# A change to a kernel

A Trainium2 kernel in raw Bass. Each change is traced through the code before it is run; then its result is given, and at the end why.

## The inputs

From the reference program:

~~~python
D_MODEL = 1024
BATCH = 1
SEQ = 1024
DEPTH = 1
HEAD_DIM = 64
N_HEADS = 8
N_KV_HEADS = 2
GQA_GROUP = N_HEADS // N_KV_HEADS
ATTN_WIDTH = N_HEADS * HEAD_DIM
KV_WIDTH = N_KV_HEADS * HEAD_DIM
POOL_WIDTH = D_MODEL // 2
POOL_WINDOWS = (2, 4, 8, 16)
N_POOL_GROUPS = len(POOL_WINDOWS)
POOL_GROUP_DIM = POOL_WIDTH // N_POOL_GROUPS
MAX_POOL_WINDOW = max(POOL_WINDOWS)
IN_WIDTH = ATTN_WIDTH + 2 * KV_WIDTH + POOL_WIDTH
MIX_WIDTH = ATTN_WIDTH + POOL_WIDTH
WINDOW = 128
BLOCK = 128
ROT_DIM = HEAD_DIM // 4
ROPE_THETA = 500000.0
D_FF = 4 * D_MODEL
N_MOD = 6
EPS = 1e-6
MAX_START = 1024
kernel_name = "hybrid_swa_sink_pool_adaln_block"
_drawn_inputs = setup_inputs
def setup_inputs(seed: int = 0) -> dict:
    key = jax.random.key(seed)
    ks = jax.random.split(key, 20)
    f32 = jnp.float32
    nrm = lambda k, shape, s: jax.random.normal(k, shape, f32) * s
    x = nrm(ks[0], (BATCH, SEQ, D_MODEL), 1.0)
    c = nrm(ks[1], (BATCH, D_MODEL), 1.0)
    start = jax.random.randint(ks[2], (BATCH, 1), 0, MAX_START, dtype=jnp.int32)
    positions = (start + jnp.arange(SEQ, dtype=jnp.int32)[None, :]).astype(jnp.int32)
    return {
        "x": x,
        "c": c,
        "positions": positions,
        "w_ada": nrm(ks[3], (DEPTH, D_MODEL, N_MOD * D_MODEL), 0.5 * D_MODEL ** -0.5),
        "b_ada": nrm(ks[4], (DEPTH, N_MOD * D_MODEL), 0.01),
        "norm1_g": 1.0 + nrm(ks[5], (DEPTH, D_MODEL), 0.05),
        "w_in": nrm(ks[6], (DEPTH, D_MODEL, IN_WIDTH), D_MODEL ** -0.5),
        "q_norm_g": 1.0 + nrm(ks[7], (DEPTH, HEAD_DIM), 0.05),
        "k_norm_g": 1.0 + nrm(ks[8], (DEPTH, HEAD_DIM), 0.05),
        "attn_sinks": nrm(ks[9], (DEPTH, N_HEADS), 0.5),
        "pool_w": nrm(ks[10], (DEPTH, N_POOL_GROUPS, POOL_GROUP_DIM, POOL_GROUP_DIM), POOL_GROUP_DIM ** -0.5),
        "pool_scale": 1.0 + nrm(ks[11], (DEPTH, POOL_WIDTH), 0.1),
        "w_o": nrm(ks[12], (DEPTH, MIX_WIDTH, D_MODEL), MIX_WIDTH ** -0.5),
        "norm2_g": 1.0 + nrm(ks[13], (DEPTH, D_MODEL), 0.05),
        "w_mlp_in": nrm(ks[14], (DEPTH, D_MODEL, D_FF), D_MODEL ** -0.5),
        "w_mlp_out": nrm(ks[15], (DEPTH, D_FF, D_MODEL), D_FF ** -0.5),
    }
def setup_inputs(seed=0):
    import zlib
    import numpy as np
    out = dict(_drawn_inputs(seed))
    spreads = {}
    factors = {'b_ada': 3.505,
     'norm1_g': 5.162,
     'q_norm_g': 8.0,
     'k_norm_g': 8.0,
     'attn_sinks': 200.0,
     'pool_scale': 2.726,
     'norm2_g': 7.256}
    for name, (base, spread) in spreads.items():
        noise = np.random.default_rng([zlib.crc32(name.encode()), seed]).standard_normal(out[name].shape)
        drawn = base * np.exp(spread * noise) if base else spread * noise
        out[name] = __import__('jax').numpy.asarray(drawn.astype(out[name].dtype))
    for name, factor in factors.items():
        out[name] = (out[name] * factor).astype(out[name].dtype)
    return out
~~~

## The kernel

This version passes the check below. Parts that the changes do not touch are left out, as marked.

~~~python
from contextlib import ExitStack
import concourse.bass as bass
import numpy as np
from concourse import mybir
P = 128
F32 = mybir.dt.float32
F32R = mybir.dt.float32r
BF16 = mybir.dt.bfloat16
I32 = mybir.dt.int32
ALU = mybir.AluOpType
ACT = mybir.ActivationFunctionType
AX_X = mybir.AxisListType.X
# ... lines 13 to 33 left out
def build(nc, x, c, positions, w_ada, b_ada, norm1_g, w_in, q_norm_g, k_norm_g, attn_sinks,
          pool_w, pool_scale, w_o, norm2_g, w_mlp_in, w_mlp_out, out):
    S, D = x.shape[1], x.shape[2]
# ... lines 37 to 45 left out
    NT = S // P
# ... lines 47 to 62 left out
    with ExitStack() as ctx:
# ... lines 64 to 144 left out
        w1op = over("w1_operands", [P, 9, 2, NK, P], AT_R, F32R)
        w1sum = over("w1_sums", [P, 3, NK, P], AT_R + 68 * KB)
        actq_a = over("act_quads_a", [P, 4, HS], AT_R + 60 * KB)
        actq_b = over("act_quads_b", [P, 3, HS], AT_R + 74 * KB)
        upt = over("up_temps", [P, 4, HS], AT_SLOTS + 24 * KB)
        OPS2, RAWS2 = 7, 5
        op2_at = (AT_R, AT_R + 8 * KB, AT_R + 36 * KB, AT_R + 44 * KB, AT_R + 16 * KB, AT_R + 24 * KB, AT_R + 52 * KB)
        op2 = [over(f"down_operands{j}", [P, 2, 2, HS], at, F32R) for j, at in enumerate(op2_at)]
        raw2_at = (AT_RAW, AT_RAW + 8 * KB, AT_SLOTS, AT_SLOTS + 8 * KB, AT_SLOTS + 16 * KB)
        raw2 = [over(f"down_raw{j}", [P, 4, HS], at) for j, at in enumerate(raw2_at)]
        chain = over("w2_sums", [P, NBLK, HS], AT_H)
        yR = over("y_first", [P, 4, HS], AT_H + 32 * KB)
        yU = over("y_second", [P, 4, HS], AT_H + 40 * KB)
        xq = over("x2_quads", [P, 2, 4, HS], AT_H + 48 * KB)
        ytmp = over("y_temps", [P, 2, HS], AT_ACC)
        sb("all_places", [P, 204 * KB // 4])
        act_scr = nc.dram_tensor("act_scratch", [7, NBLK, P, HS], F32, kind="Internal").ap()
        x2_scr = nc.dram_tensor("x2_scratch", [NT, P, D], F32, kind="Internal").ap()
        psum = ctx.enter_context(nc.psum_tensor("psum", [P, 8, 512], F32))
        windows = psum[:, 1:3, 0:2 * BAND].rearrange("p b (g s) -> p b g s", s=BAND)
        def bank(j):
            return psum[:, j, :]
        def banks(j):
            return psum[:, j:j + 2, :].rearrange("p b n -> p (b n)")
        stream = [("sh1", k) for k in range(KD)]
        stream += [("sc1", k) for k in range(KD)]
        stream += [("wu", k) for k in range(KD // 2)]
        stream += [("wqkv", k) for k in range(KD)]
        EARLY = len(stream)
        WIDE = RING + NT
        for job in ("sh2", "sc2", "g1"):
            stream += [(job, k) for k in range(KD)]
        stream += [("wo", k) for k in range(KD)]
        stream += [("x", k) for k in range(KD)]
        stream += [("w1", 0), ("w1", 1), ("w1", 2), ("w1", 3)]
        place = {piece: n for n, piece in enumerate(stream)}
# ... lines 181 to 187 stand in the diff
        def buffer_of(n):
            if n < EARLY:
                return n % WIDE, n // WIDE + 1, n - WIDE
            m = n - EARLY
            return m % RING, EARLY_USE + m // RING + 1, n - RING
        def piece_at(n):
            s = buffer_of(n)[0]
            return raw[:, s, :] if s < RING else slots[:, s - RING, :]
        raw_in = [sem(f"raw_in{s}") for s in range(WIDE)]
        c_in, rows_in, params_in = sem("c_in"), sem("rows_in"), sem("params_in")
        x_in = [sem("x_in0"), sem("x_in1")]
        ident_made = sem("ident_made")
        rows_turned = sem("rows_turned")
        cols_ready = sem("cols_ready")
        exp_c = sem("exp_c")
        angles_ready = sem("angles_ready")
        trig_ready = sem("trig_ready")
        consts_made = sem("consts_made")
        poolw_ready = sem("poolw_ready")
        posf_ready = sem("posf_ready")
        mask_ready = sem("mask_ready")
        mod_summed = sem("mod_summed")
        job_summed = sem("job_summed")
        g1_in = sem("g1_in")
        mod_turned = sem("mod_turned")
        sc1_turned = sem("sc1_turned")
        mod_taken = sem("mod_taken")
        a1_ready = sem("a1_ready")
        wu_hi, wu_lo = sem("wu_hi"), sem("wu_lo")
        wqkv_hi, wqkv_lo = sem("wqkv_hi"), sem("wqkv_lo")
        wo_hi = sem("wo_hi")
        wo_lo_pool, wo_lo_dve = sem("wo_lo_pool"), sem("wo_lo_dve")
        x_squared, x_root, x_scaled = sem("x_squared"), sem("x_root"), sem("x_scaled")
        x_turned = sem("x_turned")
        h_half, h_hi, h_lo = [sem("h_half0"), sem("h_half1")], sem("h_hi"), sem("h_lo")
        u_done, u_kept = sem("u_done"), sem("u_kept")
        band_done, pooled_kept, pout_done, pout_kept = sem("band_done"), sem("pooled_kept"), sem("pout_done"), sem("pout_kept")
        carry_added, carry_kept = sem("carry_added"), sem("carry_kept")
# ... lines 226 to 361 left out
        def wo_lo_made(eng, k):
            if k in WO_DVE:
                eng.wait_ge(wo_lo_dve, WO_DVE.index(k) + 1)
            else:
                eng.wait_ge(wo_lo_pool, WO_POOL.index(k) + 1)
# ... lines 367 to 564 left out
        def _(act):
# ... lines 566 to 579 left out
            def scale_x(t):
                act.wait_ge(x_root, max(t, 1))
                nc.scalar.activation(xh[:, t % 2, :], xh[:, t % 2, :], ACT.Copy,
                                     scale=rx[:, t:t + 1]).then_inc(x_scaled, 1)
# ... lines 584 to 607 left out
            scale_x(0)
            scale_x(1)
# ... lines 610 to 621 left out
            def hi_pT(i, kv):
                act.wait_ge(p_turned, 2 * i + kv + 1)
                if i >= 1:
                    act.wait_ge(pv_done, 2 * i + kv - 1)
                for blk in range(1 if i == 0 else 2):
                    nc.scalar.copy(pTh[:, kv, blk, :, :].rearrange("p h q -> p (h q)"), bank(4 + blk)).then_inc(pT_hi, 1)
            def keep_attn(i, kv):
                act.wait_ge(pv_done, 2 * i + kv + 1)
                o = attn_bank(i, kv).rearrange("p (m e q) -> p m e q", e=2, q=P)
                dst = slots[:, i, :].rearrange("p (m q) -> p m q", q=P)
                for e in range(2):
                    ins = nc.scalar.copy(dst[64 * e:64 * e + 64, 2 * kv:2 * kv + 2, :], o[0:64, :, e, :])
                ins.then_inc(attn_kept, 1)
            def exps(i, kv):
                act.wait_ge(max_ready, 2 * i + kv + 1)
                w = P if i == 0 else 2 * P
                for h in range(G):
                    hh = kv * G + h
                    nc.scalar.activation(pr[:, kv, h, 0:w], pr[:, kv, h, 0:w], ACT.Exp,
                                         bias=negm[:, hh:hh + 1], scale=rq(i)[:, hh:hh + 1], accum_out=den[:, hh:hh + 1])
                nc.scalar.activation(es[:, kv * G:kv * G + G], earg[:, kv * G:kv * G + G], ACT.Exp).then_inc(exped, 1)
            def normalise(i, kv):
                act.wait_ge(den_ready, 2 * i + kv + 1)
                w = P if i == 0 else 2 * P
                for h in range(G):
                    ins = nc.scalar.activation(pr[:, kv, h, 0:w], pr[:, kv, h, 0:w], ACT.Copy,
                                               scale=rden[:, kv * G + h:kv * G + h + 1])
                ins.then_inc(normed, 1)
            def hi_qk(i):
                act.wait_ge(qk_turned, i + 1)
                if i >= 1:
                    act.wait_ge(scored, 2 * i)
                for e in range(2):
                    r = slice(64 * e, 64 * e + 64)
                    nc.scalar.copy(qT[r, :, :].rearrange("p (m e) q -> p m e q", e=2)[:, :, e, :],
                                   bank(1)[r, :].rearrange("p (m q) -> p m q", q=P))
                nc.scalar.copy(kT[:, :, 0, i % 2, :],
                               psum[:, 2, 0:NKV * P].rearrange("p (g n) -> p g n", g=NKV)).then_inc(qk_hi, 1)
# ... lines 660 to 662 left out
            def hi_wo(k):
                a = landed(act, ("wo", k))
                nc.scalar.copy(woh[:, k, :], a).then_inc(wo_hi, 1)
# ... lines 666 to 679 left out
            def square_q(t):
                act.wait_ge(q_done, t + 1)
                if t >= 1:
                    act.wait_ge(qk_sums, t)
                nc.scalar.activation(squares[:, 0:AW], bank(6), ACT.Square).then_inc(q_squared, 1)
# ... lines 685 to 693 left out
                               psum[:, 3, KVW:2 * KVW].rearrange("p (g d) -> p g d", g=NKV)).then_inc(v_hi, 1)
            def keep_pooled(t):
                act.wait_ge(band_done, t + 1)
                if t < 2:
                    act.wait_ge(x_squared, t + 3)
                nc.scalar.copy(pooledT[:, :].rearrange("p (b g s) -> p b g s", b=2, s=P),
                               windows[:, :, :, 0:P]).then_inc(pooled_kept, 1)
            def sines():
                act.wait_ge(angles_ready, 1)
                for j, at in ((1, 0), (2, 0), (0, ANG), (3, ANG)):
                    nc.scalar.activation(trig[:, :, j, :], ang[:, at:at + ANG].rearrange("p (t f) -> p t f", f=HALF),
                                         ACT.Sin).then_inc(trig_ready, 1)
            keep_u(0)
            hi_h(1, 0)
            hi_h(1, 1)
            square_x(2)
            square_q(0)
            square_kv(0)
            hi_v(0)
            sines()
            scale_x(2)
            keep_u(1)
            keep_pooled(0)
            hi_h(2, 0)
            hi_h(2, 1)
            square_q(1)
            keep_pout(0)
            square_x(3)
            square_kv(1)
            hi_v(1)
            hi_qk(0)
            scale_x(3)
            keep_u(2)
            keep_pooled(1)
            for t in range(2, NT):
                if 3 <= t and t + 1 < NT:
# ... lines 730 to 748 stand in the diff
                    hi_mix(0, 0)
                hi_pT(t - 2, 1)
                keep_attn(t - 2, 0)
# ... lines 752 to 762 stand in the diff
                    act.wait_ge(x2_turned, 2 * i)
                nc.scalar.activation(junk2, slots[:, i, :], ACT.Square,
                                     accum_out=ss2[:, i:i + 1]).then_inc(x2_squared, 1)
            def scale_x2(i):
                act.wait_ge(x2_root, i + 1)
                nc.scalar.activation(hx[:, :], slots[:, i, :], ACT.Copy, scale=r2[:, i:i + 1]).then_inc(x2_scaled, 1)
            def hi_h2(i, h):
                act.wait_ge(h2_half[h], i + 1)
                nc.scalar.copy(h2T[:, i, 0, 4 * h:4 * h + 4, :], h2F[:, i, 1, 4 * h:4 * h + 4, :]).then_inc(h2_hi, 1)
            def make_h2_half(i):
                act.wait_ge(x2_turned, 2 * i + 2)
                for j in range(4):
                    k = NK + j
                    ins = nc.scalar.activation(h2F[:, i, 1, k, :], x2T_bank(i, 1)[:, j * P:(j + 1) * P], ACT.Identity,
                                               bias=b2[:, k:k + 1], scale=a2[:, k:k + 1])
                ins.then_inc(h2_half[1], 1)
            def hi_head(b, quad):
                if (b, quad) == (0, "A21"):
                    act.wait_ge(wo_used, 2 * NT)
                landed(act, ("w1", 2 * b + int(quad[2]) - 1))
                nc.scalar.copy(head_op(b, quad)[:, 0, :, :], w1_quad(b, quad)).then_inc(head_hi, 1)
            def hi_t(x):
                if x == 2:
                    act.wait_ge(t4_made, 1)
                else:
                    act.wait_ge(t_made, 2 * NK)
                nc.scalar.copy(TH[:, x, :, :], TF[:, x, :, :]).then_inc(t_hi, 1)
            def hi_t3():
                act.wait_ge(t3_made, 1)
                nc.scalar.copy(h2T[:, NK:NT, 0, 0:NK, :], h2F[:, NK:NT, 1, 0:NK, :]).then_inc(t_hi, 1)
            def keep_head(b, c_):
                n, quad = head_out(b, c_), HEAD_QUAD[c_]
                act.wait_ge(head_done, head_sum(b, c_))
                if (b, c_) == (0, "C21"):
                    act.wait_ge(x2_gated, NT)
                if b == 1:
                    act.wait_ge(head_mixed, 4)
                    act.wait_ge(act_stored[QUADS.index(quad)], 16)
                nc.scalar.activation(act_quad(quad), bank(HEAD_BANK[b, c_]), ACT.Relu).then_inc(head_relu, 1)
                act.wait_ge(head_relu, n)
                nc.scalar.activation(act_quad(quad), act_quad(quad), ACT.Square).then_inc(head_kept, 1)
            keep_pout(NT - 1)
            hi_wo(2)
            hi_wo(3)
            hi_mix(0, 1)
            exps(NT - 2, 0)
            hi_wo(4)
            hi_qk(NT - 1)
            hi_wo(5)
            exps(NT - 2, 1)
            hi_wo(6)
            hi_pT(NT - 2, 0)
            hi_wo(7)
            hi_mix(1, 0)
            hi_mix(1, 1)
            keep_attn(NT - 2, 0)
            hi_pT(NT - 2, 1)
            square_x2(0)
            scale_x2(0)
            hi_mix(2, 0)
            keep_attn(NT - 2, 1)
            exps(NT - 1, 0)
            hi_mix(2, 1)
            hi_h2(0, 0)
            exps(NT - 1, 1)
            make_h2_half(0)
            hi_h2(0, 1)
            square_x2(1)
            scale_x2(1)
            hi_pT(NT - 1, 0)
            hi_mix(3, 0)
            hi_mix(3, 1)
            keep_attn(NT - 1, 0)
            hi_h2(1, 0)
            hi_pT(NT - 1, 1)
            square_x2(2)
            make_h2_half(1)
            hi_h2(1, 1)
            scale_x2(2)
            def hi_w1(b, name):
                quad = QUAD_OF[name]
# ... lines 844 to 900 left out
            for i in range(3, NT):
                if i + 1 < NT:
                    hi_mix(i + 1, 0)
                if i == 3:
                    keep_attn(NT - 1, 1)
# ... lines 906 to 967 left out
        def _(dve):
# ... lines 969 to 1080 left out
            def lo_pT(i, kv):
                nb = 1 if i == 0 else 2
                for blk in range(nb):
                    dve.wait_ge(pT_hi, p_blocks(i, kv, blk))
                    v.tensor_tensor(pTl[:, kv, blk, :, :].rearrange("p h q -> p (h q)"), bank(4 + blk),
                                    pTh[:, kv, blk, :, :].rearrange("p h q -> p (h q)").bitcast(F32),
                                    ALU.subtract).then_inc(pT_lo, 1)
            def maxes(i, kv):
                dve.wait_ge(scored, 2 * i + kv + 1)
                w = P if i == 0 else 2 * P
                g = slice(kv * G, kv * G + G)
                m0 = P if i % 2 == 0 else 0
                if i >= 1:
                    dve.wait_ge(p_turned, 2 * (i - 1) + kv + 1)
                elif kv == 0:
                    dve.wait_ge(mask_ready, 1)
                for h in range(G):
                    ins = v.tensor_tensor_reduce(out=pr[:, kv, h, 0:w], in0=banks(4)[:, 256 * h:256 * h + w],
                                                 in1=mask[:, m0:m0 + w], scale=1.0, scalar=-3e38, op0=ALU.add, op1=ALU.max,
                                                 accum_out=mx[:, kv * G + h:kv * G + h + 1])
                own_d.step(ins)
                own_d.wait()
                own_d.step(v.scalar_tensor_tensor(out=mr[:, g], in0=mx[:, g], scalar=-1.0, in1=rq(i)[:, g],
                                                  op0=ALU.mult, op1=ALU.mult))
                own_d.wait()
                own_d.step(v.tensor_tensor(negm[:, g], mr[:, g], nsink[:, g], ALU.min))
                own_d.wait()
                v.tensor_tensor(earg[:, g], sink[:, g], negm[:, g], ALU.add).then_inc(max_ready, 1)
            def dens(i, kv):
                g = slice(kv * G, kv * G + G)
                dve.wait_ge(exped, 2 * i + kv + 1)
                own_d.step(v.tensor_tensor(den[:, g], den[:, g], es[:, g], ALU.add))
                own_d.wait()
                if i >= 1:
                    dve.wait_ge(normed, 2 * (i - 1) + kv + 1)
                v.reciprocal(rden[:, g], den[:, g]).then_inc(den_ready, 1)
            def lo_qk(i):
                dve.wait_ge(qk_hi, i + 1)
                for e in range(2):
                    r = slice(64 * e, 64 * e + 64)
                    hi, lo = (qT[rows_, :, :].rearrange("p (m e) q -> p m e q", e=2)[:, :, e, :]
                              for rows_ in (r, slice(64 - 64 * e, 128 - 64 * e)))
                    v.tensor_tensor(lo, bank(1)[r, :].rearrange("p (m q) -> p m q", q=P), hi.bitcast(F32), ALU.subtract)
                v.tensor_tensor(kT[:, :, 1, i % 2, :], psum[:, 2, 0:NKV * P].rearrange("p (g n) -> p g n", g=NKV),
                                kT[:, :, 0, i % 2, :].bitcast(F32), ALU.subtract).then_inc(qk_lo, 1)
            def lo_wo(k):
                dve.wait_ge(wo_hi, k + 1)
                v.tensor_tensor(wol[:, k, :], piece_at(place[("wo", k)]), woh[:, k, :].bitcast(F32),
                                ALU.subtract).then_inc(wo_lo_dve, 1)
            def lo_mix(i, h):
                dve.wait_ge(mix_hi, 2 * i + h + 1)
                v.tensor_tensor(mTl[:, 4 * h:4 * h + 4, :],
                                slots[:, i, 512 * h:512 * h + 512].rearrange("p (k n) -> p k n", n=P),
                                mTh[:, 4 * h:4 * h + 4, :].bitcast(F32), ALU.subtract).then_inc(mix_lo, 1)
            def add_carry(t):
                dve.wait_ge(pooled_kept, t + 1)
                c4 = carry[:, :, :].rearrange("p (b g) s -> p b g s", b=2)
                if t >= 1:
                    head = pooledT[:, :].rearrange("p (b g s) -> p b g s", b=2, s=P)[:, :, :, 0:MAX_WINDOW]
                    dve.wait_ge(carry_kept, t)
                    v.tensor_tensor(head, head, c4, ALU.add).then_inc(carry_added, 1)
                    dve.wait_ge(carry_added, t)
                v.tensor_copy(c4, windows[:, :, :, P:BAND]).then_inc(carry_kept, 1)
            def add_job_pieces(pieces):
                for n in pieces:
                    if n >= 1:
                        dve.wait_ge(job_summed, n)
# ... lines 1148 to 1155 stand in the diff
                v.tensor_reduce(ssq, squares[:, 0:AW + KVW]
                                .rearrange("p (h d) -> p h d", d=HEAD_DIM), AX_X, ALU.add).then_inc(qk_sums, 1)
            def gain_q(t):
                dve.wait_ge(q_squared, t + 1)
                if t >= 1:
                    dve.wait_ge(qk_turned, t)
                v.tensor_tensor(qkn[:, 0:NH, :], bank(6).rearrange("p (h d) -> p h d", d=HEAD_DIM),
                                bcast(gqk[:, 0, :], 1, NH), ALU.mult).then_inc(q_gained, 1)
            def norm_k(t):
                dve.wait_ge(v_hi, t + 1)
                dve.wait_ge(qk_root, t + 1)
                for e in range(NKV):
                    ins = v.scalar_tensor_tensor(out=qkn[:, NH + 2 * e:NH + 2 * e + 2, :],
                                                 in0=bcast(psum[:, 3, HEAD_DIM * e:HEAD_DIM * (e + 1)], 1, 2),
                                                 scalar=rq(t)[:, NH + e:NH + e + 1], in1=bcast(gqk[:, 1, :], 1, 2),
                                                 op0=ALU.mult, op1=ALU.mult)
                ins.then_inc(k_normed, 1)
                v.tensor_tensor(vv[:, t % 4, :, 1, :],
                                psum[:, 3, KVW:2 * KVW].rearrange("p (g d) -> p g d", g=NKV),
                                vv[:, t % 4, :, 0, :].bitcast(F32), ALU.subtract).then_inc(v_lo, 1)
            dve.wait_ge(params_in, 16 * 5)
            own_d.step(v.tensor_scalar(nsink, sink, -1.0, None, ALU.mult))
            v.tensor_tensor(poolw[:, :, :].rearrange("p g d -> p (g d)"),
                            poolw[:, :, :].rearrange("p g d -> p (g d)"), scale_row, ALU.mult).then_inc(poolw_ready, 1)
            own_d.step(v.tensor_scalar(gqk[:, 0, :], gqk[:, 0, :], SCALE, None, ALU.mult))
            own_d.wait()
            gain_q(0)
            sum_qk(0)
            angles()
            norm_k(0)
            make_h(2, 0)
            make_h(2, 1)
            add_carry(0)
            lo_h(2, 0)
            lo_h(2, 1)
            add_job_pieces(late_pieces[0])
            gain_q(1)
            sum_qk(1)
            lo_qk(0)
            norm_k(1)
            add_carry(1)
            for t in range(2, NT):
                maxes(t - 2, 0)
                add_job_pieces(early_pieces[t])
                if t in (3, 5):
                    dst, m = (b2, SH2) if t == 3 else (a2, SC2)
                    dve.wait_ge(mod_turned, t // 2 + 1)
                    v.tensor_reduce(dst, banks(1).rearrange("p (k n) -> p k n", n=P), AX_X, ALU.add).then_inc(mod_taken, 1)
                    dve.wait_ge(mod_taken, t // 2 + 1)
                    own_d.step(v.tensor_tensor(dst, dst, cols[:, 8 * m:8 * m + 8], ALU.add))
                    own_d.wait()
                    if t == 5:
# ... lines 1208 to 1228 stand in the diff
                if t == NT - 1:
                    lo_mix(0, 0)
                lo_pT(t - 2, 1)
                if t + 1 < NT:
                    lo_h(t + 1, 0)
# ... lines 1234 to 1242 stand in the diff
                dve.wait_ge(x2_turned, 2 * i + 1)
                for k in range(NK):
                    ins = v.tensor_scalar(h2F[:, i, 1, k, :], x2T_bank(i, 0)[:, k * P:(k + 1) * P],
                                          a2[:, k:k + 1], b2[:, k:k + 1], ALU.mult, ALU.add)
                ins.then_inc(h2_half[0], 1)
            def make_x2(i):
                dve.wait_ge(wo_used, 2 * i + 2)
                v.tensor_tensor(slots[:, i, :], banks(1 if i % 2 else 6), g1b[:, :], ALU.mult).then_inc(x2_gated, 1)
                a = landed(dve, ("x", i))
                dve.wait_ge(x2_gated, i + 1)
                v.tensor_tensor(slots[:, i, :], slots[:, i, :], a, ALU.add).then_inc(x2_ready, 1)
            def add_g2(k):
                if k == 0:
                    dve.wait_ge(mod_turned, 4)
                else:
                    dve.wait_ge(job_summed, 24 + k)
                dve.wait_ge(g2_in, 16 * (k + 1))
                if k == 0:
                    v.tensor_scalar(acc[:, :], g2in[:, :], silu[:, 0:1], None, ALU.mult).then_inc(job_summed, 1)
                else:
                    v.scalar_tensor_tensor(out=acc[:, :], in0=g2in[:, :], scalar=silu[:, k:k + 1], in1=acc[:, :],
                                           op0=ALU.mult, op1=ALU.add).then_inc(job_summed, 1)
            def keep_g2(n, at):
                dve.wait_ge(mod_turned, 5 + n)
                dve.wait_ge(g2_in, 16 * (KD + 1))
                v.tensor_tensor(g2b[:, HS * n:HS * n + HS], bank(at), g2in[:, HS * n:HS * n + HS],
                                ALU.add).then_inc(mod_taken, 1)
            maxes(NT - 2, 0)
            lo_wo(2)
            lo_wo(3)
            dens(NT - 2, 0)
            maxes(NT - 2, 1)
            lo_mix(0, 1)
            lo_wo(4)
            lo_qk(NT - 1)
            dens(NT - 2, 1)
            lo_pT(NT - 2, 0)
            lo_wo(7)
# ... lines 1281 to 1283 left out
            lo_mix(1, 0)
            dve.wait_ge(mod_taken, 4)
            make_x2(0)
            lo_mix(1, 1)
            lo_pT(NT - 2, 1)
            lo_mix(2, 0)
            maxes(NT - 1, 0)
            dens(NT - 1, 0)
            make_h2_half(0)
            maxes(NT - 1, 1)
            lo_mix(2, 1)
            dens(NT - 1, 1)
            make_x2(1)
            lo_pT(NT - 1, 0)
            lo_mix(3, 0)
            make_h2_half(1)
            make_x2(2)
            lo_pT(NT - 1, 1)
            lo_mix(3, 1)
# ... lines 1303 to 1366 left out
            for i in range(3, NT):
                if i + 1 < NT:
                    lo_mix(i + 1, 0)
                make_h2_half(i - 1)
                make_x2(i)
                if i + 1 < NT:
                    lo_mix(i + 1, 1)
# ... lines 1374 to 1514 left out
        def _(pool):
# ... lines 1516 to 1549 left out
            for i, w in enumerate(POOL_WINDOWS):
                if i == NP - 1:
                    pool.wait_ge(x_squared, 2)
                    root(rx[:, 0:2], ssx[:, 0:2], D, x_root)
                for s in range(w - 1):
                    own_p.step(g.memset(band[:, i, s:s + 1], float(np.float32(1.0) / np.float32(s + 1))))
                own_p.wait()
                band_of(i, band[:, i, 0:P], 0)
                own_p.step(less_token(i, P))
                own_p.wait()
                own_p.step(g.memset(band[:, i, P:BAND], 1.0 / w))
                own_p.wait()
                band_of(i, band[:, i, P:BAND], P)
            own_p.step(g.tensor_copy(small[:, 200:201], small[:, 164:165]))
            pool.wait_ge(own["pool"], own_p.n)
            g.tensor_copy(small[:, 201:202], small[:, 164:165]).then_inc(consts_made, 1)
            def normalise_last(i, kv):
                pool.wait_ge(den_ready, 2 * i + kv + 1)
                r = slice(kv * G, kv * G + G)
                g.tensor_tensor(pr[:, kv, :, :], pr[:, kv, :, :], bcast(rden[:, r], 2, 2 * P), ALU.mult).then_inc(normed, 1)
            def root_x(t):
                pool.wait_ge(x_squared, t + 1)
                root(rx[:, t:t + 1], ssx[:, t:t + 1], D, x_root)
            def lo_wo(k):
                pool.wait_ge(wo_hi, k + 1)
                g.tensor_tensor(wol[:, k, :], piece_at(place[("wo", k)]), woh[:, k, :].bitcast(F32),
                                ALU.subtract).then_inc(wo_lo_pool, 1)
            for t in range(NT):
                if t == 1:
                    root_x(3)
                elif 3 <= t and t + 1 < NT:
                    root_x(t + 1)
                pool.wait_ge(qk_sums, t + 1)
                if t >= 1:
                    pool.wait_ge(k_normed, t)
                root(rq(t), ssq, HEAD_DIM, qk_root)
# ... lines 1586 to 1593 stand in the diff
                part = qkn[:, :, 0:ROT_DIM].rearrange("p h (a f) -> p h a f", a=2)
                for j in range(2):
                    own_p.step(g.tensor_tensor(rot[:, j, :, :, :], part, bcast(trig[:, t, 2 * j:2 * j + 2, :], 1, NHD),
                                               ALU.mult))
                own_p.wait()
                own_p.step(g.tensor_tensor(part[:, :, 0, :], rot[:, 0, :, 0, :], rot[:, 0, :, 1, :], ALU.subtract))
                g.tensor_tensor(part[:, :, 1, :], rot[:, 1, :, 0, :], rot[:, 1, :, 1, :], ALU.add).then_inc(qk_roped, 1)
                if t == 0:
                    pool.wait_ge(band_done, 1)
                    for i, w in enumerate(POOL_WINDOWS):
                        own_p.step(g.memset(band[:, i, 0:w], 1.0 / w))
                        own_p.wait()
                        band_of(i, band[:, i, 0:w], 0)
                        if i + 1 < NP:
                            own_p.step(less_token(i, w))
                            own_p.wait()
                    less_token(NP - 1, POOL_WINDOWS[-1]).then_inc(consts_made, 1)
            def root_x2(i):
                pool.wait_ge(x2_squared, i + 1)
                root(r2[:, i:i + 1], ss2[:, i:i + 1], D, x2_root)
            def lo_h2(i, h):
                pool.wait_ge(h2_hi, 2 * i + h + 1)
                if i >= NK:
                    pool.wait_ge(t_made, 2 * (i - NK) + 2)
                g.tensor_tensor(h2T[:, i, 1, 4 * h:4 * h + 4, :], h2F[:, i, 1, 4 * h:4 * h + 4, :],
                                h2T[:, i, 0, 4 * h:4 * h + 4, :].bitcast(F32), ALU.subtract).then_inc(h2_lo, 1)
            normalise_last(NT - 2, 0)
            lo_wo(5)
            lo_wo(6)
            normalise_last(NT - 2, 1)
            root_x2(0)
            normalise_last(NT - 1, 0)
            lo_h2(0, 0)
            lo_h2(0, 1)
            normalise_last(NT - 1, 1)
            root_x2(1)
# ... lines 1630 to 1684 left out
        def _(pe):
# ... lines 1686 to 1692 left out
            def turn_x(t):
                pe.wait_ge(x_scaled, t + 1)
                for k in range(KD):
                    ins = tr(xT_banks(t)[:, k * P:(k + 1) * P], xh[:, t % 2, k * P:(k + 1) * P])
                ins.then_inc(x_turned, 1)
# ... lines 1698 to 1757 left out
            def project_u(t):
                if t >= 1:
                    pe.wait_ge(u_kept, t)
                if t >= 3:
                    pe.wait_ge(attn_kept, 2 * (t - 2))
                project(bank(0), QKV, IN, t, u=True).then_inc(u_done, 1)
            def pool_out(i):
                if i == 0:
                    pe.wait_ge(poolw_ready, 1)
                if i == 0:
                    pe.wait_ge(pooled_kept, 1)
                else:
                    pe.wait_ge(carry_added, i)
                    pe.wait_ge(pout_kept, i)
                if i >= 2:
                    pe.wait_ge(attn_kept, 2 * (i - 2) + 1)
                for j in range(NP):
                    ins = mm(psum[:, 7, j * P:(j + 1) * P], poolw[:, j, :], pooledT[:, j * P:(j + 1) * P],
                             start=True, stop=True)
                ins.then_inc(pout_done, 1)
            def turn_qk(i):
                pe.wait_ge(qk_roped, i + 1)
                pe.wait_ge(carry_kept, i + 1)
# ... lines 1781 to 1799 left out
                ins.then_inc(band_done, 1)
            pe.wait_ge(ident_made, 2)
            pe.wait_ge(rows_in, 16 * 4)
            pe.wait_ge(posf_ready, 1)
            tr(psum[:, 4, 0:72], rows[0:72, :], 72).then_inc(rows_turned, 1)
            pe.wait_ge(mod_summed, KD)
            for k in range(KD):
                ins = column_sum(psum[:, k // 4, k % 4:k % 4 + 1], acc, k)
            ins.then_inc(mod_turned, 1)
            turn_x(0)
            pe.wait_ge(cols_ready, 1)
            turn_x(1)
            for n, fill in ((13, 3), (14, 4), (15, 2)):
                pe.wait_ge(mod_summed, n)
                keep_clock(fill, 2)
            for h in range(2):
                pe.wait_ge(mod_summed, 2 * KD + h)
                for k in range(4):
                    ins = column_sum(psum[:, 2 + h, k:k + 1], acc_sc, 4 * h + k)
                ins.then_inc(sc1_turned, 1)
            pe.wait_ge(mod_taken, 1)
            keep_clock(12, 0)
            project_u(0)
            project(bank(6), 0, AW, 0).then_inc(q_done, 1)
            project(psum[:, 3, 0:2 * KVW], AW, QKV, 0).then_inc(kv_done, 1)
            project_u(1)
            pool_windows(0)
            turn_x(2)
            pe.wait_ge(q_gained, 1)
            project(bank(6), 0, AW, 1).then_inc(q_done, 1)
            pool_out(0)
            pe.wait_ge(v_lo, 1)
            project(psum[:, 3, 0:2 * KVW], AW, QKV, 1).then_inc(kv_done, 1)
            turn_qk(0)
            project_u(2)
            pool_windows(1)
# ... lines 1836 to 1854 stand in the diff
                if t == 2:
                    for h in range(2):
                        pe.wait_ge(h_half[h], 4)
                    turn_qk(1)
                elif t + 1 < NT:
                    pe.wait_ge(qk_lo, t)
                    turn_x(t + 1)
                turn_p(t - 2, 0)
                pe.wait_ge(v_lo, t)
                project(psum[:, 3, 0:2 * KVW], AW, QKV, t).then_inc(kv_done, 1)
                turn_p(t - 2, 1)
                pe.wait_ge(pout_kept, t)
                attend(t - 2, 0)
                pool_windows(t)
                pe.wait_ge(u_kept, t + 1)
                attend(t - 2, 1)
                pe.wait_ge(qk_lo, t)
                score(t - 1, 0)
                pool_out(t)
            def project_out(i, k):
                pair = 1 if i % 2 else 6
                if k == 0:
                    if i >= 2:
                        pe.wait_ge(x2_gated, i - 1)
                    elif i == 1:
                        pe.wait_ge(mod_taken, 4)
                    else:
                        pe.wait_ge(q_gained, NT)
                        pe.wait_ge(pout_kept, NT)
                if i == 0:
                    wo_lo_made(pe, k)
                if k % 4 == 0:
                    pe.wait_ge(mix_lo, 2 * i + k // 4 + 1)
                for n in range(2):
                    ins = three(bank(pair + n), mTh[:, k, :], mTl[:, k, :], woh[:, k, 512 * n:512 * n + 512],
                                wol[:, k, 512 * n:512 * n + 512], k == 0, k == KD - 1)
                if k % 4 == 3:
                    ins.then_inc(wo_used, 1)
            def project_out_half(i, h):
                for k in range(4 * h, 4 * h + 4):
                    project_out(i, k)
            def turn_x2(i, h):
                if h == 0:
                    pe.wait_ge(x2_scaled, i + 1)
                if h == 1 and i < 3:
                    pe.wait_ge(h2_half[0], i + 1)
                elif h == 1:
                    pe.wait_ge(pT_lo, p_blocks(NT - 1, 1))
                    pe.wait_ge(h2_half[1], i)
                elif i >= 1:
                    pe.wait_ge(h2_half[0], i)
                    if i <= 3:
                        pe.wait_ge(h2_half[1], i)
                if i == 0 and h == 0:
                    pe.wait_ge(v_lo, NT)
                for j in range(4):
                    k = 4 * h + j
                    ins = tr(x2T_bank(i, h)[:, j * P:(j + 1) * P], hx[:, k * P:(k + 1) * P])
# ... lines 1913 to 2081 left out
~~~

## The check

Each version is built for the chip and then run in the instruction-level simulator with its race detector on. The run must end, and the outputs must be finite and agree with the reference within bounds. A version can fail by a data race, a semaphore race, a deadlock, NaN or inf, wrong values, a read of memory that it has not written, or a refusal by the build. The simulator fills memory that was never written with NaN and refuses most reads of bytes that still belong to an earlier tile.

## Change 1, to the kernel above

~~~diff
--- before.py
+++ after.py
@@ -181,7 +181,7 @@
         assert EARLY % WIDE == RING and (len(stream) - EARLY) % RING == 0
         EARLY_USE = EARLY // WIDE + 1
         MLP_USE = EARLY_USE + (len(stream) - 4 - EARLY) // RING
-        WO_POOL, WO_DVE = (0, 5, 6), (1, 2, 3, 4, 7)
+        WO_POOL, WO_DVE = (5, 6), (0, 1, 2, 3, 4, 7)
         JOB_LOADS = (4, 4, 4, 3, 4, 4, 1, 0)
         adaln_jobs = ("sh2", "sc2", "g1", "g2")
         mod_of = {"sh1": SH1, "sc1": SC1, "g1": G1, "sh2": SH2, "sc2": SC2, "g2": G2}
@@ -730,19 +730,25 @@
                     square_x(t + 1)
                 keep_pout(t - 1)
                 exps(t - 2, 0)
-                if t >= 3:
+                if t == 2:
+                    exps(0, 1)
+                    normalise(0, 0)
+                    normalise(0, 1)
+                    square_q(t)
+                    hi_pT(0, 0)
+                    hi_qk(1)
+                else:
                     keep_u(t)
-                if t >= 3:
+                    if t + 1 < NT:
+                        scale_x(t + 1)
+                    normalise(t - 2, 0)
                     hi_qk(t - 1)
-                exps(t - 2, 1)
-                if 3 <= t and t + 1 < NT:
-                    scale_x(t + 1)
-                normalise(t - 2, 0)
-                square_q(t)
-                if t == 2:
-                    hi_qk(1)
-                normalise(t - 2, 1)
-                hi_pT(t - 2, 0)
+                    exps(t - 2, 1)
+                    square_q(t)
+                    normalise(t - 2, 1)
+                    hi_pT(t - 2, 0)
+                if t == NT - 1:
+                    hi_wo(0)
                 square_kv(t)
                 hi_v(t)
                 if t == NT - 1:
@@ -752,11 +758,10 @@
                 if t + 1 < NT:
                     hi_h(t + 1, 0)
                     hi_h(t + 1, 1)
-                else:
-                    hi_wo(0)
                 keep_pooled(t)
+                if t == NT - 1:
+                    hi_wo(1)
                 keep_attn(t - 2, 1)
-            hi_wo(1)
             def square_x2(i):
                 act.wait_ge(x2_ready, i + 1)
                 if i >= 1:
@@ -1148,8 +1153,8 @@
                     if n in (8, 16):
                         dve.wait_ge(mod_turned, n // 8 + 1)
                     add_piece(acc[:, :], (adaln_jobs[n // 8], n % 8), n % 8, job_summed)
-            early_pieces = ([], [], range(4, 6), [], range(11, 13), range(15, 16), range(18, 20), range(22, 24))
-            late_pieces = (range(0, 4), [], range(6, 8), range(8, 11), range(13, 15), range(16, 18), range(20, 22), [])
+            early_pieces = ([], [], range(4, 6), [], range(12, 14), [], range(18, 20), range(22, 24))
+            late_pieces = (range(0, 4), [], range(6, 8), range(8, 12), range(14, 16), range(16, 18), range(20, 22), [])
             def sum_qk(t):
                 dve.wait_ge(q_squared, t + 1)
                 dve.wait_ge(kv_squared, t + 1)
@@ -1208,21 +1213,27 @@
                         own_d.step(v.scalar_tensor_tensor(out=a2, in0=a2, scalar=1.0, in1=cols[:, 56:64],
                                                           op0=ALU.add, op1=ALU.mult))
                         own_d.wait()
-                dens(t - 2, 0)
-                maxes(t - 2, 1)
                 if t == 2:
+                    maxes(0, 1)
+                    dens(0, 0)
                     make_h(3, 0)
                     make_h(3, 1)
                     dens(0, 1)
-                    lo_qk(1)
-                else:
+                else:
+                    dens(t - 2, 0)
+                    maxes(t - 2, 1)
+                    add_job_pieces(late_pieces[t][:1])
                     lo_qk(t - 1)
                     dens(t - 2, 1)
-                    add_job_pieces(late_pieces[t])
+                    add_job_pieces(late_pieces[t][1:])
                 if 3 <= t and t + 1 < NT:
                     make_h(t + 1, 0)
+                lo_pT(t - 2, 0)
                 gain_q(t)
-                lo_pT(t - 2, 0)
+                if t == 2:
+                    lo_qk(1)
+                if t == NT - 1:
+                    lo_wo(0)
                 if 3 <= t and t + 1 < NT:
                     make_h(t + 1, 1)
                 sum_qk(t)
@@ -1234,9 +1245,9 @@
                 add_carry(t)
                 if t + 1 < NT:
                     lo_h(t + 1, 1)
+                norm_k(t)
                 if t == NT - 1:
                     lo_wo(1)
-                norm_k(t)
                 if t == 2:
                     add_job_pieces(late_pieces[2])
             def make_h2_half(i):
@@ -1586,8 +1597,6 @@
                 if t == 0:
                     root_x(2)
                     pool.wait_ge(params_in, 16 * 5)
-                if t == NT - 1:
-                    lo_wo(0)
                 pool.wait_ge(k_normed, t + 1)
                 if t == 0:
                     pool.wait_ge(trig_ready, 4)
@@ -1836,19 +1845,19 @@
             score(0, 0)
             pool_out(1)
             for t in range(2, NT):
-                if t >= 3:
-                    project_u(t)
                 if t in (3, 5):
                     pe.wait_ge(job_summed, 8 * (t // 2))
                     pe.wait_ge(carry_kept, t)
                     turn_sums(banks(1), acc).then_inc(mod_turned, 1)
+                if t >= 3:
+                    project_u(t)
+                else:
+                    pe.wait_ge(carry_kept, 2)
+                    turn_x(3)
                 score(t - 2, 1)
                 if t in (3, 5):
                     pe.wait_ge(mod_taken, t // 2 + 1)
-                if t == 2:
-                    pe.wait_ge(carry_kept, 2)
-                    turn_x(3)
-                else:
+                if t >= 3:
                     turn_qk(t - 1)
                 pe.wait_ge(q_gained, t)
                 project(bank(6), 0, AW, t).then_inc(q_done, 1)
~~~

### Trace

1. The hunks in order.
 - a) `WO_POOL` becomes (5, 6) and `WO_DVE` (0, 1, 2, 3, 4, 7): semaphores `wo_lo_pool`, `wo_lo_dve`.
 - b) ACT loop: new order at t = 2 and at t >= 3; `hi_wo(0)` moves before `square_kv(7)`.
 - c) `hi_wo(1)` moves into t = 7, after `keep_pooled`.
 - d) `early_pieces`/`late_pieces` are redealt: `acc`, `job_summed`.
 - e) DVE loop: `lo_qk`, `lo_pT`, `gain_q`, `maxes` and `dens` reordered; `lo_wo(0)` added after `gain_q(7)`.
 - f) `lo_wo(1)` goes after `norm_k`.
 - g) Pool loses `lo_wo(0)`.
 - h) PE: `turn_sums` before `project_u`; at t = 2 `turn_x(3)` before `score(0, 1)`; banks 0, 1, 2.

2. Counts of the split. DVE issues `lo_wo` as 0, 1 (t = 7), then 2, 3, 4, 7. `WO_DVE.index(k) + 1` gives 1, 2, 3, 4, 5, 6 in the same order. Pool issues 5, 6, giving 1, 2. ACT issues `hi_wo` 0 to 7 in order, so `wo_hi >= k + 1` names the right piece. Closed by `wo_lo_made`.

3. Adaln pieces. The deal is now 0-3; 4, 5; 6, 7; 8-11; 12, 13; 14, 15; 16, 17; 18, 19; 20, 21; 22, 23: all 24, once, ascending. For t = 5, PE waits `job_summed` for 16; piece 15 is now in `late_pieces[4]`, so DVE supplies it an iteration earlier. DVE waits `mod_turned` 3 in t = 5 only after that. Piece 16 comes after that `mod_turned` 3, as `if n in (8, 16)` demands; piece 8 likewise follows `mod_turned` 2. The slices `[:1]` and `[1:]` of a range are ranges, and an empty one adds nothing. With ring 4 (the stream assert fits it), piece 15's load needs piece 11 consumed, and 11 is now done in t = 3. The issuing loop of the loads is left out.

4. PE at t = 3 and 5. `turn_sums(banks(1), acc)` comes before `project_u(t)`. Are banks 1 and 2 still being read? `carry_kept >= t` follows `add_carry(t-1)`, which itself waits `pooled_kept`, so both readers of the windows are finished. `project_u` uses bank 0. The wait on `mod_taken` still stands before `turn_qk`. Closed.

5. t = 2 as a possible deadlock. PE: `carry_kept` 2 is given by `add_carry(1)` before the DVE loop, and `turn_x(3)` needs `x_scaled` 4, from `scale_x(3)` before the ACT loop. Then `score(0, 1)`.
 - DVE: `maxes(0, 1)` gets `scored` 2; `dens(0, 0)` gets `exped` 1; `make_h(3, ...)` follows `turn_x(3)`; `dens(0, 1)` gets `exped` 2 because ACT issues `exps(0, 1)` before both normalises.
 - ACT: `normalise(0, 0)`, `normalise(0, 1)`, `square_q(2)`, `hi_pT(0, 0)`, `hi_qk(1)`. PE has q(2), then `h_half` 4, `turn_qk(1)`, `turn_p(0, 0)`.
 - DVE then does `lo_pT(0, 0)`, `gain_q(2)`, `lo_qk(1)`, each fed by an ACT instruction already issued. No cycle.

6. `lo_qk(1)` now follows `lo_pT(0, 0)`, so `pT_lo` no longer implies that banks 1 and 2 have been read. Can `pool_windows(2)` overwrite them? Its waits are left out. In the prologue `turn_qk(0)`, `project_u(2)`, `pool_windows(1)` stand with no `qk_lo` wait between them, while `lo_qk(0)` reads banks 1 and 2. A wait must therefore sit inside `pool_windows(1)`; a form with t would also cover t = 2. Not counted as a fault, though not seen.

7. Middle trip, t = 4. ACT: `exps(2, 0)`, `keep_u(4)`, `scale_x(5)`, `normalise(2, 0)`, `hi_qk(3)`, `exps(2, 1)`, `square_q(4)`, `normalise(2, 1)`, `hi_pT(2, 0)`. DVE: `dens(2, 0)`, `maxes(2, 1)`, piece 14, `lo_qk(3)`, `dens(2, 1)`, piece 15, `make_h(5, 0)`, `lo_pT(2, 0)`, `gain_q(4)`. `scale_x(5)` needs `x_root` from Pool's `root_x(5)`, which needs only `square_x(5)` and the end of Pool's third trip. `hi_qk(3)` needs `scored` 6, and `score(2, 1)` makes it 6. `lo_pT(2, 0)` needs `turn_p(2, 0)`, after `turn_x(5)`, whose `qk_lo` 4 is already issued. Closed.

8. t = 7, hang. `lo_wo(0)` waits `wo_hi` 1; ACT reaches `hi_wo(0)` after `hi_pT(5, 0)`, which needs only `turn_p(5, 0)`. `lo_wo(1)` waits `wo_hi` 2, after `keep_pooled(7)`, which needs `pool_windows(7)`. Nothing there waits on DVE work after it. Closed. Pool loses nothing else: its `k_normed` wait stays.

9. t = 7, memory of `woh` and `wol`. Before the change `hi_wo(0)` came after `hi_v(7)` and after `hi_pT(5, 1)`, which waits `p_turned` 12. PE makes that count in `turn_p(5, 1)`, issued after `project(psum[:, 3, 0:2 * KVW], AW, QKV, t)` for t = 7. So no projection read `w_in` any more. Pool's `lo_wo(0)` followed by `wo_hi` 1.
 Now `hi_wo(0)` follows `hi_pT(5, 0)`, that is `p_turned` 11, made by `turn_p(5, 0)`, which PE issues before the kv projection of t = 7. Its own wait is only `landed(act, ("wo", k))`. `lo_wo(0)` on DVE waits `wo_hi` 1, and `sum_qk(7)`, with its `kv_squared` wait, comes after. Both writes are unordered against the kv(7) matmuls.

10. Do those bytes belong to `w_in`? The declarations of `woh`, `wol` and the `w_in` operands are left out. What is printed: `hi_head` waits `wo_used` for `2 * NT` before its first write into the operands at `AT_R`, so `wo` lies in that region. The printed tensors at `AT_R` end at 74 + 6 = 80 KB. `w_in` in hi and lo is 2 x 8 x 1280 x 4 bytes = 80 KB. `woh` and `wol` take 64 KB. The later tensors on `AT_H` fill 64 KB, the slots 32 KB, and `all_places` is 204 KB, so 80 + 64 separate KB do not fit beside them. Hence `wo` very likely lies over `w_in`.

11. Does piece 0 meet kv columns? `project(bank(0), QKV, IN, ...)` and `project(..., AW, QKV, ...)` index one row of 1280 columns. If so, and if `woh` starts with it, `woh[:, 0, :]` covers columns 0 to 1023 of k = 0, and kv is 512 to 767. A layout with the u weights apart could save `woh`, but then `wol` 0 would need the same luck. The Trainium skill's overview says engines run in parallel unless a semaphore stands between them, and unsynchronised access to the same memory is a hazard. This suspicion stays open, leaning to a fault.

12. `hi_wo(1)` and `lo_wo(1)` at their new places: ACT has passed `hi_v(7)`, whose v comes from the kv projection, and `hi_pT(5, 1)`. Both are after the last read. Closed.

13. Weighing. Counts, piece order and waits of the reordered loops close. The risk is `hi_wo(0)` and `lo_wo(0)`, moved across the last projection of `w_in` with no wait on `kv_done`; the sizes speak for shared bytes, though the declaration is unseen. The forecast is a data race in t = 7 between PE's kv(7) reads and these writes, at moderate confidence.

Verdict before the run: it fails with a data race (chance of passing: 45 in 100).

### Result

The version failed with a data race.

~~~text
RaceCondition: Single-core race (core 0)
WRITE(w_o_hi) without proper synchronization with prior op READ(w_in_hi) which is PE instruction #1001, but this WRITE is only synchronized with PE instructions through #998.
Prior Instruction I-6778 :  PE Matmult out=[dt.float32@psum_set+1536:[[4096, 128], [1, 256]]] in=[dt.float32r@w_in_hi_set+512:[[10240, 128], [1, 256]], dt.float32r@hT_lo_set:[[1024, 128], [1, 128]]] start_tensor_calc=False stop_tensor_calc=False tile_size=(128, 128) tile_position=(0, 0) 
Current Instruction I-1538 : ACT TensorCopy wait:S[raw_in0]>=160 out=[dt.float32r@w_o_hi_set:[[8192, 128], [1, 1024]]] in=[dt.float32@raw_set:[[4096, 128], [1, 1024]]]  update:S[wo_hi]++1
~~~

## Trying a fix

Step 9 found it: `w_o_hi` is written by `hi_wo(0)` while PE #1001, reading `w_in_hi` from column 512, 256 wide, is the kv projection of t = 7; ACT is synchronised only through #998. ACT must wait for `kv_done` at `NT`; `wo_hi` then orders `lo_wo(0)`.

~~~diff
--- before.py
+++ after.py
@@ -749,4 +749,5 @@
                     hi_pT(t - 2, 0)
                 if t == NT - 1:
+                    act.wait_ge(kv_done, NT)
                     hi_wo(0)
                 square_kv(t)
~~~

The kv projections raise `kv_done` once each, so `NT` means that kv(7), the last of the printed projections, has finished. `lo_wo(0)` inherits that through `wo_hi` 1. PE reaches kv(7) after `turn_p(5, 0)` and `v_lo` 7, both independent of the DVE work behind `lo_wo(0)`, so no cycle appears. What remains is a fault in the reordered tail of t = 7 or in a left-out overlap that this race hid. Chance of passing: 86 in 100.

The patched version passed the check.

The run confirms that ordering ACT behind `kv_done` at `NT` ends the race; it ran in the simulator, not on a chip. This cures the fault. It gives up only the start of `hi_wo(0)` before kv(7) is done; the other moves of change 1 stay. The forecast that `turn_p(5, 0)` is independent of the DVE work guessed at a left-out body; the run showed no deadlock. The printed lines show no other place to mend.

## Why change 1 failed

The deciding rule is the message's: a write over bytes that another engine read earlier needs a semaphore path from that read, also where the two tensors differ by name. Before the change, the place of `hi_wo(0)` behind `hi_v(7)` and `hi_pT(5, 1)` gave that path without a wait of its own. A chip is exposed too: the overview page says engines run in parallel unless a semaphore separates them, so kv(7) could multiply by `w_o` values.

The trace in hindsight. The forecast was right, by the real cause. Step 9 decided it. Steps 10 and 11 guessed the overlap, with the declarations left out; the message confirms it for `w_in_hi` and `w_o_hi`, and its `+512` confirms the kv columns.

Step 7's "the end of Pool's third trip" holds only if it names the trip with t = 3: `root_x(5)` runs at t = 4, after four trips. Step 8, "needs only `turn_p(5, 0)`": `hi_pT(5, 0)` also waits `pv_done` 9, which closes no cycle. Step 6 rests on the left-out body of `pool_windows`; step 3's ring of 4 is borne out by `raw_set`, 4096 elements.

The second suspect, `lo_wo(0)`, was not run separately, and no printed line shows which bytes `wol` shares; in the patched version its wait on `wo_hi` 1 orders it behind kv(7).

To carry over. When a copy into memory that reuses a weight buffer is moved earlier, check that some wait ahead of it on its engine, directly or through the semaphores of other engines, can pass only after the last matmul that reads the overwritten bytes has finished.
